# A change to a kernel

A Trainium2 kernel in raw Bass. Each change is traced through the code before it is run; then its result is given, and at the end why.

## The inputs

From the reference program:

~~~python
D_MODEL = 1024
BATCH = 1
SEQ = 512
DEPTH = 2
DEC_BATCH = 1
DEC_SEQ = 32
PAST_LEN = 256
CHUNK = 64
HEAD_DIM = 64
H_A = 8
H_B = 4
H_C = 16
D_A = H_A * HEAD_DIM
D_B = H_B * 2 * HEAD_DIM
D_C = H_C * HEAD_DIM
IN_AB = 3 * D_A + 3 * D_B
IN_C = 3 * D_C + H_C
A_LEFT_CHUNKS = 8
A_PAST = A_LEFT_CHUNKS * CHUNK
A_BAND = A_PAST + CHUNK
REL_CLIP = 128
D_FF = 2816
N_SUB = 3
MACARON_W = 0.5
Q_BLOCK = 128
EPS = 1e-6
NEG_INF = -1e30
FORGET_BIAS_INIT = 3.0
ATTN_SCALE = HEAD_DIM ** -0.5
kernel_name = 'hybrid_chunk_stream_encoder_step'
_drawn_inputs = setup_inputs
def setup_inputs(seed: int = 0) -> dict:
    key = jax.random.key(seed)
    ks = jax.random.split(key, 32)
    n_even = (DEPTH + 1) // 2
    n_odd = DEPTH // 2
    a_win = min(A_PAST, PAST_LEN)
    def nrm(k, shape, s):
        return jax.random.normal(k, shape, jnp.float32) * s
    return {
        'x_prompt': nrm(ks[0], (BATCH, SEQ, D_MODEL), 1.0),
        'x_sample': nrm(ks[1], (DEC_BATCH, DEC_SEQ, D_MODEL), 1.0),
        'c_prompt': nrm(ks[2], (BATCH, D_MODEL), 1.0),
        'c_sample': nrm(ks[3], (DEC_BATCH, D_MODEL), 1.0),
        'cache_a_k': nrm(ks[4], (n_even, DEC_BATCH, a_win, H_A, HEAD_DIM), 1.0),
        'cache_a_v': nrm(ks[5], (n_even, DEC_BATCH, a_win, H_A, HEAD_DIM), 1.0),
        'cache_b_k': nrm(ks[6], (n_even, DEC_BATCH, PAST_LEN, H_B, 2 * HEAD_DIM), 1.0),
        'cache_b_v': nrm(ks[7], (n_even, DEC_BATCH, PAST_LEN, H_B, 2 * HEAD_DIM), 1.0),
        'cache_c_k': nrm(ks[8], (n_odd, DEC_BATCH, PAST_LEN, H_C, HEAD_DIM), 1.0),
        'cache_c_v': nrm(ks[9], (n_odd, DEC_BATCH, PAST_LEN, H_C, HEAD_DIM), 1.0),
        'cache_c_logf': jax.nn.log_sigmoid(FORGET_BIAS_INIT + nrm(ks[10], (n_odd, DEC_BATCH, PAST_LEN, H_C), 1.0)),
        'w_ada': nrm(ks[11], (DEPTH, D_MODEL, 3 * N_SUB * D_MODEL), 0.1 * D_MODEL ** -0.5),
        'b_ada': nrm(ks[12], (DEPTH, 3 * N_SUB * D_MODEL), 0.02),
        'norm_pre': 1.0 + nrm(ks[13], (DEPTH, N_SUB, D_MODEL), 0.05),
        'norm_post': 1.0 + nrm(ks[14], (DEPTH, N_SUB, D_MODEL), 0.05),
        'ffn_w_gate': nrm(ks[15], (DEPTH, 2, D_MODEL, D_FF), D_MODEL ** -0.5),
        'ffn_w_up': nrm(ks[16], (DEPTH, 2, D_MODEL, D_FF), D_MODEL ** -0.5),
        'ffn_w_down': nrm(ks[17], (DEPTH, 2, D_FF, D_MODEL), D_FF ** -0.5),
        'w_in_ab': nrm(ks[18], (n_even, D_MODEL, IN_AB), D_MODEL ** -0.5),
        'w_out_ab': nrm(ks[19], (n_even, D_A + D_B, D_MODEL), (D_A + D_B) ** -0.5),
        'relpos_a': nrm(ks[20], (n_even, H_A, 2 * REL_CLIP + 1), 0.2),
        'lambda_b': nrm(ks[21], (n_even, 4, HEAD_DIM), 0.1),
        'subln_b': 1.0 + nrm(ks[22], (n_even, 2 * HEAD_DIM), 0.05),
        'w_in_c': nrm(ks[23], (n_odd, D_MODEL, IN_C), D_MODEL ** -0.5),
        'b_f': FORGET_BIAS_INIT + nrm(ks[24], (n_odd, H_C), 0.5),
        'w_out_c': nrm(ks[25], (n_odd, D_C, D_MODEL), D_C ** -0.5),
    }
def setup_inputs(seed=0):
    import zlib
    import numpy as np
    out = dict(_drawn_inputs(seed))
    spreads = {}
    factors = {'relpos_a': 2.927}
    for name, (base, spread) in spreads.items():
        noise = np.random.default_rng([zlib.crc32(name.encode()), seed]).standard_normal(out[name].shape)
        drawn = base * np.exp(spread * noise) if base else spread * noise
        out[name] = __import__('jax').numpy.asarray(drawn.astype(out[name].dtype))
    for name, factor in factors.items():
        out[name] = (out[name] * factor).astype(out[name].dtype)
    return out
~~~

## The kernel

This version passes the check below. Parts that the changes do not touch are left out, as marked.

~~~python
from contextlib import ExitStack
import numpy as np
import concourse.bass as bass
from concourse import mybir
F32 = mybir.dt.float32
F32R = mybir.dt.float32r
I32 = mybir.dt.int32
ALU = mybir.AluOpType
ACT = mybir.ActivationFunctionType
AX = mybir.AxisListType
P = 128
DM = 1024
KT = DM // P
SEQ, DEC, PAST = 512, 32, 256
TOK = SEQ + DEC
HALF = TOK // 2
# ... lines 17 to 19 left out
QT = SEQ // P
D_FF = 2816
FT = D_FF // P
HD = 64
# ... lines 24 to 28 left out
PSLOTS = 4
NRAW, NREG = 4, 3
KIND = ["ffn", "ab", "ffn", "ffn", "c", "ffn"]
# ... lines 32 to 49 left out
SCORE_STEPS = {0: 2, 2: 2, 4: 4, 8: 2}
TURN_STEPS = {"a": (4, 8, 11), "c": (4, 8, 11), "b": (5, 9, 11), None: (4, 8, 11)}
GU_JOBS = {0: {f: 4 + i for i, f in enumerate((4, 6, 8, 10, 12, 14, 16, 18))},
# ... lines 53 to 72 left out
        self.order = []
# ... lines 74 to 137 left out
    for j, kind in enumerate(KIND):
# ... lines 139 to 179 left out
def program(nc, ins, outs):
# ... lines 181 to 198 left out
    rel_scratch = nc.dram_tensor("rel_scratch", (8, P, 384), F32, kind="Internal").ap()
# ... lines 200 to 214 left out
    with ExitStack() as ctx:
        def sem(name):
            return ctx.enter_context(nc.semaphore(name))
        cursor = [((nc.sbuf_base + 63) // 64) * 64]
        def sb_at(name, shape, dt, offset):
            return nc.alloc_sbuf_tensor_at(name, shape, dt, offset=offset)
        def size(shape):
            return int(np.prod(shape[1:])) * 4
        def sb(name, shape, dt=F32):
            t = sb_at(name, shape, dt, cursor[0])
            cursor[0] += (size(shape) + 31) // 32 * 32
            return t
# ... lines 227 to 229 left out
        x = sb("x", [P, KT, TOK])
        h_at = cursor[0]
        h_hi = sb("h_hi", [P, KT, TOK], F32R)
        lo_at = cursor[0]
        h_lo = sb("h_lo", [P, KT, TOK], F32R)
        y = sb_at("y", [P, KT, TOK], F32, h_at)
        pre = sb_at("pre", [P, KT, TOK], F32, lo_at)
        work_at = cursor[0]
        work = sb("work", [P, 2, TOK])
# ... lines 239 to 244 stand in the diff
        acc = sb("acc", [P, 2, JOB])
        rstd = sb_at("rstd", [P, 2, HALF], F32, acc_at)
        root = sb_at("root", [P, 2, 2, GT], F32, acc_at + size([1, 2, HALF]))
        q_c = sb_at("q_c", [P, 2, GT], F32, acc_at + size([1, 2, HALF]) + size([1, 2, 2, GT]))
        assert size([1, 2, HALF]) + size([1, 6, GT]) <= size([1, 2, JOB])
        ident = sb("ident", [P, P])
# ... lines 251 to 272 left out
        union = cursor[0]
        act_hi = sb("act_hi", [P, FT, TOK], F32R)
        act_lo = sb("act_lo", [P, FT, TOK], F32R)
        end = cursor[0]
        assert end <= nc.sbuf_usable_end, (end, nc.sbuf_usable_end)
        slot_hi = {("r", i): w_hi[:, i] for i in range(NREG)}
        slot_lo = {("r", i): w_lo[:, i] for i in range(NREG)}
        def slots(kind, n, at, cols=P):
            for i in range(n):
                hl = sb_at(f"{kind}_slot{i}", [P, 2, KT, cols], F32R, at + i * size([1, 2, KT, cols]))
                slot_hi[kind, i], slot_lo[kind, i] = hl[:, 0], hl[:, 1]
            return at + n * size([1, 2, KT, cols])
        assert slots("l", 2, lo_at) <= lo_at + size([1, KT, TOK])
        assert slots("x", 3, union + size([1, FT + 10, TOK])) <= end
        slots("e", 3, union + 2 * size([1, KT, TOK]))
# ... lines 288 to 301 left out
        x_nat = sb_at("x_nat", [P, QT + 1, DM], F32, union)
        rows_at = union + size([1, QT + 1, DM])
        c_rows = sb_at("c_rows", [16, P], F32, rows_at)
        norm_rows = sb_at("norm_rows", [96, P], F32, rows_at + 512)
        ada_rows = sb_at("ada_rows", [72, 2, P], F32, rows_at + 1024)
        lam_in = sb_at("lam_in", [P, 4, HD], F32, rows_at + 2048)
        rel_in = sb_at("rel_in", [8, 257], F32, rows_at + 3072)
        rel_rev = sb_at("rel_rev", [8, 384], F32, rows_at + 3072 + 1056)
        start_at = rows_at + 3072 + 1056 + 1536
        start_w = sb_at("start_w", [P, JOB_U * len(START), 2, JOB], F32, start_at)
        silu_at = start_at + size([1, JOB_U * len(START), 2, JOB])
        silu_pad = sb_at("silu_pad", [P, P + 32 * KT], F32, silu_at)
        silu_first = silu_pad[:, 0:P]
        silu_w = silu_pad[:, P:].rearrange("p (k c) -> p k c", c=32)
        sel4 = sb_at("sel4", [P, 2], F32, silu_at + size([1, P + 32 * KT]))
        assert silu_at + size([1, P + 32 * KT + 2]) <= end
# ... lines 318 to 325 stand in the diff
        ck_nat = sb("ck_nat", [P, 2, 2, P])
        cv_nat = sb("cv_nat", [P, 2, 2, P])
        ckT = sb("ckT", [P, 2, PAST])
        probs = sb("probs", [P, PSLOTS, SEQ])
# ... lines 330 to 332 left out
        mixer_top = cursor[0]
        rel_bias = sb("rel_bias", [P, 8, 2 * P])
        dist = sb("dist", [P, SEQ])
        b_nat = sb("b_nat", [P, 4, QT + 1, P])
        assert cursor[0] <= nc.sbuf_usable_end, (cursor[0], end)
        dist_i = sb_at("dist_i", [P, SEQ], I32, mixer_top + 8 * 1024 + 2048)
        cursor[0] = mixer_top
        dk_b = sb("dk_b", [P, 2, 2, SEQ + PAST + DEC])
# ... lines 341 to 343 left out
        logf = sb("logf", [16, TOK])
        decay = sb("decay", [16, SEQ + PAST + DEC])
        assert cursor[0] <= nc.sbuf_usable_end, (cursor[0], end)
        z_t = sb_at("z_t", [16, TOK], F32, mixer_top)
        e_t = sb_at("e_t", [16, TOK], F32, mixer_top + 2176)
        u_t = sb_at("u_t", [16, TOK], F32, mixer_top + 2 * 2176)
        l_t = sb_at("l_t", [16, TOK], F32, mixer_top + 3 * 2176)
        ones16 = sb_at("ones16", [16, TOK], F32, mixer_top + 4 * 2176)
        lin = ctx.enter_context(nc.psum_tensor("lin", [P, 4, 512], F32))
        ps_s = ctx.enter_context(nc.psum_tensor("ps_s", [P, 2, 512], F32))
        ps_t = ctx.enter_context(nc.psum_tensor("ps_t", [P, 512], F32))
        ps_o = ctx.enter_context(nc.psum_tensor("ps_o", [P, 512], F32))
        def pair(a):
            return lin[:, 2 * a:2 * a + 2, 0:HALF]
        def bank(b):
            return lin[:, b, 0:HALF]
        def half(a):
            return slice(a * HALF, (a + 1) * HALF)
        def groups(a):
            return ((0, slice(0, HALF)),) if a == 0 else ((0, slice(HALF, SEQ)), (1, slice(SEQ, TOK)))
# ... lines 364 to 423 left out
        h_lo_done = sem("h_lo_done")
        acc_step = sem("acc_step")
        acc_folded = sem("acc_folded")
        job_summed = sem("job_summed")
# ... lines 428 to 433 stand in the diff
        cache_v = [sem(f"cache_v{k}") for k in range(2)]
        kv_stored = [sem(f"kv_stored{k}") for k in range(2)]
        lf_stored = sem("lf_stored")
        s_ps = sem("s_ps")
        s_added = sem("s_added")
# ... lines 439 to 495 left out
        off = {"ab": dict(s=0, tr=0, pv=0, ot=0, inv=0, comb=0, ev=0), "c": dict(counts["ab"][9])}
        off["c"]["ev"] = 27
        off["c"]["ot"] += 8
        class Stage:
            def __init__(self, kind, st):
# ... lines 501 to 503 left out
                self.par = (st - 1) % 2 if st >= 1 else None
                self.new = st % 2 if st < 8 else None
# ... lines 506 to 508 left out
                self.order = [(t, hh) for t in (3, 2, 1, 0, QT) for hh in (0, 1)]
            def at(self, key):
                return off[self.kind][key] + counts[self.kind][self.st][key]
            def ev(self):
                return off[self.kind]["ev"] + (3 + 3 * self.st if self.st else 3)
# ... lines 514 to 518 left out
        def stages(emit, kind, after_first=None):
            emit(Stage(kind, 0))
            if after_first is not None:
# ... lines 522 to 524 left out
        def settle(eng):
            eng.sem_inc(settled, 1)
        def next_unit(st):
            return U["q", st.j, st.st + 1, 0] if st.st < 7 else U["o", st.j, 0] if st.st == 7 else None
        def split_next(half_split, st, s):
            if st.new is not None and s >= 0 and s % 4 < 2 and s < 10:
                k = s // 4 + 1 + ahead(st)
# ... lines 532 to 537 stand in the diff
            if ahead(st):
                return {0: range(6), 1: (6,), 2: (7,), 4: (8,), 6: (9,), 8: (10,), 10: (11,)}.get(s, ())
            return (s,) if s < LIN_STEPS else ()
        def evac_steps(st):
            return (1, 4, 12) if ahead(st) else (4, 8, 12)
        def tr_plan(st):
            lag = 3 if st.att == "b" else 2
            found = []
            for s in range(STEPS + 2):
                j = s - lag
                if st.att is not None and 0 <= j < 10 and (st.att != "b" or j % 2):
                    found.append((s, "probs"))
                if st.new is not None and s in TURN_STEPS[st.att]:
                    found.append((TURN_STEPS[st.att].index(s), "turn"))
            return found
        def turn_bank(st, i):
            return ps_o if st.st == 0 and i == 1 else ps_t
        nat_first = [(a, t) for t in (0, 1) for a in (0, 1)]
        nat_last = [(a, t) for t in (2, 3, QT) for a in (0, 1)]
        nat_turns = [(src, a, t) for t in (2, 3, QT) for src in "xy" for a in (0, 1)]
        def first_bank(n):
            return (lin[:, 0, :], lin[:, 2, :], ps_t, ps_o)[n]
        def turn_to(n):
            return (lin[:, 1, :], ps_s[:, 1, :], lin[:, 0, :], lin[:, 2, :], ps_t, ps_o,
                    lin[:, 3, :], lin[:, 1, :], ps_s[:, 1, :], ps_t, lin[:, 0, :], lin[:, 2, :])[n]
        def turn_of(src, n):
            a, t = nat_last[n]
            return nat_turns.index((src, a, t))
        def end_cols(j, a):
            return slice(0, 2 * P) if j + 1 == NSUB else half(a)
        def late_tokens(buf, base, t):
            flat = buf[:].rearrange("p a b n -> p (a b n)") if len(buf.shape) == 4 else buf[:].rearrange("p a n -> p (a n)")
            c = base + t * P - HALF
            return flat[:, c:c + rows(t)]
        def keys(t):
            return (t + 1) * P if t < QT else PAST + DEC
        def rows(t):
            return P if t < QT else DEC
        def score_bank(j, t):
            at = keys(1) if t == 0 else 0
            return ps_s[0:rows(t), j % 2, at:at + keys(t)]
# ... lines 579 to 594 left out
        def adds(j, a, m):
            before = sum(2 * (KT - 1 - len(APART[k])) for k in KIND[:j])
            order = item_order(KIND[j])
            return before + sum(0 < q < APART[KIND[j]][0] for q, _ in order[:order.index((m, a)) + 1])
        def slot_before(j, a, m):
            order = item_order(KIND[j])
# ... lines 601 to 618 left out
        def _(sp):
# ... lines 620 to 627 left out
            def load(name, src, cols=P):
# ... lines 629 to 632 left out
                sp.dma_start(raw[:, u["slot"], 0:u["tiles"], 0:cols], src).then_inc(raw_in[u["slot"]], 16)
# ... lines 634 to 644 left out
            for k, src in enumerate((norm_pre, norm_post)):
                sp.dma_start(norm_rows[48 * k:48 * k + 48, :],
                             src.rearrange("l s (k p) -> (l s k) p", p=P)).then_inc(const_in, 16)
# ... lines 648 to 659 left out
            for j, kind in enumerate(KIND):
# ... lines 661 to 675 left out
                else:
                    if kind == "c":
                        load(("f", j), wfl_d, 16)
                    for st in range(8):
# ... lines 680 to 684 left out
                        if kind == "ab" and st == 0:
                            sp.wait_ge(rel_spread, 16)
                            sp.wait_ge(unit_done, ws.after(("d", 0, 7, 2)))
                            for hd in range(8):
                                src = bass.AP(rel_scratch.tensor, 384 * P * hd + P - 1, [[384 - 1, P], [1, 2 * P]])
                                sp.dma_start(rel_bias[:, hd, :], src).then_inc(rel_loaded, 16)
# ... lines 691 to 705 left out
            for par in range(2):
                sp.wait_ge(kv_stored[par], 64 * 8)
            sp.wait_ge(lf_stored, 32)
        @block.gpsimd
        def _(pool):
            nc.gpsimd.memset(silu_pad[:], 0.0).then_inc(silu_zero, 1)
            pool.dma_start(bf_col[:], b_f.rearrange("a h -> h a")).then_inc(bf_in, 16)
            nc.gpsimd.memset(ident[:], 0.0).then_inc(pool_const, 1)
# ... lines 714 to 725 left out
            pool.dma_start(lam_in[:].rearrange("p a d -> p (a d)"),
                           lambda_b[0].rearrange("(o a) d -> o (a d)", o=1).broadcast_to([P, 4 * HD])).then_inc(lam_landed, 16)
# ... lines 728 to 797 left out
            def kv(st):
                if st.st < 8:
# ... lines 800 to 802 left out
                    pool.dma_start(ck_nat[:, st.new], cache_in[n][0][st.tile_of(0)]).then_inc(cache_k[st.new], 16)
                    pool.dma_start(cv_nat[:, st.new], cache_in[n][1][st.tile_of(0)]).then_inc(cache_v[st.new], 16)
                    if n == "c":
# ... lines 806 to 815 left out
                        for hh in range(2 if st.st else 0):
                            pool.dma_start(dk_b[:, st.new, hh, :],
                                           dec_rows[2 * st.tile_of(0) + hh].broadcast_to([P, SEQ + PAST + DEC])
                                           ).then_inc(dk_in[st.new], 16)
                    pool.wait_ge(tr_out, st.at("tr") + (counts[st.kind][st.st + 1]["tr"] - counts[st.kind][st.st]["tr"]))
                    settle(pool)
                    for src, (dp, ds) in zip((k_nat, v_nat), kv_out[n]):
                        pool.dma_start(dp[st.tile_of(0)], src[:, st.new, 0:QT, :]).then_inc(kv_stored[st.new], 16)
                        pool.dma_start(ds[st.tile_of(0)], src[0:DEC, st.new, QT, :]).then_inc(kv_stored[st.new], 16)
# ... lines 825 to 847 left out
        def _(pe):
# ... lines 849 to 990 left out
            def head_bank(j, kind, a, i, name):
# ... lines 992 to 1009 left out
                else:
                    pe.wait_ge(kv_evac, Stage(kind, 0).ev() - 3 + k + 1)
# ... lines 1012 to 1028 left out
            def gate_up(j):
                base = ITEMS * ffn_index(j)
                sums_at = {f + 2: n for f, n in GU_JOBS[j].items()}
# ... lines 1032 to 1038 left out
            def project(j, kind):
# ... lines 1040 to 1042 left out
                for part, group in enumerate(groups_of):
                    for i, (name, halves) in enumerate(group):
# ... lines 1045 to 1059 left out
                        src = (act_hi, act_lo) if kind == "ffn" else (o_hi, o_lo)
# ... lines 1061 to 1077 left out
            nc.tensor.transpose(ps_s[:, 0, 16:112], norm_rows[:], ident[0:96, 0:96]).then_inc(const_tr, 1)
            nc.tensor.transpose(ps_s[:, 1, 0:72], ada_rows[:, 0, :], ident[0:72, 0:72])
            nc.tensor.transpose(ps_s[:, 1, 72:144], ada_rows[:, 1, :], ident[0:72, 0:72]).then_inc(const_tr, 1)
            pe.wait_ge(x_in, 32)
            for m in range(KT):
# ... lines 1083 to 1086 left out
                nc.tensor.transpose(lin[:, 2 * (m % 2) + 1, 0:DEC], x_nat[0:DEC, QT, m * P:(m + 1) * P],
                                    ident[0:DEC, 0:DEC]).then_inc(xt_ps, 1)
# ... lines 1089 to 1107 left out
            def turn_forget():
                pe.wait_ge(fl_done, FL_DECAY)
                for t in range(QT + 1):
                    m = nc.tensor.transpose(ps_s[0:rows(t), 0, 16 * t:16 * t + 16],
                                            logf[:, t * P:t * P + rows(t)], ident[0:16, 0:16])
                m.then_inc(fl_ps, 1)
                for t in range(QT + 1):
                    t0 = t * P if t < QT else SEQ + PAST
                    m = nc.tensor.transpose(ps_s[0:rows(t), 1, 16 * t:16 * t + 16],
                                            decay[:, t0:t0 + rows(t)], ident[0:16, 0:16])
                m.then_inc(fl_ps, 1)
            def stage(st):
                order = st.order
                att = st.att
                evs = st.ev()
                lag = 3 if att == "b" else 2
                def lin_chunk(s, part_half):
# ... lines 1125 to 1127 left out
                    if part == 0 and part_half == 0:
                        pe.wait_ge(lo_done, u["idx"] + 1)
                        pe.wait_ge(kv_evac, evs + (0, 0 if st.st == 1 else -1, 1)[k])
                    kt = 2 * part + part_half
                    w_h, w_l = slot_hi[u["hl"]], slot_lo[u["hl"]]
                    for n, (w, mv) in enumerate(((w_h, h_hi), (w_h, h_lo), (w_l, h_hi))):
                        for a in range(2):
                            m = nc.tensor.matmul(lin[:, 2 * out + a, 0:HALF], w[:, kt, :], mv[:, kt, half(a)],
                                                 start=kt == 0 and n == 0, stop=kt == KT - 1 and n == 2)
                    if kt == KT - 1:
                        m.then_inc(unit_done, 1)
                        steps[0] += 1
                        assert ws.count[u["name"], 0] == steps[0], u["name"]
                def turn(i):
                    new, base = st.new, st.at("tr")
                    if st.st == 0 and i == 0:
# ... lines 1144 to 1150 stand in the diff
                    n = tr_plan(st).index((i, "turn"))
                    if turn_bank(st, i) is ps_t:
                        wait_tr(base + (1 if st.st == 0 and i == 2 else n))
                    if i < 2:
                        for t in range(QT):
                            m = nc.tensor.transpose(turn_bank(st, i)[:, t * P:(t + 1) * P], src[:, t * P:(t + 1) * P],
# ... lines 1157 to 1163 stand in the diff
                    m.then_inc(tr_ps, 1)
# ... lines 1165 to 1195 stand in the diff
                    if att == "b":
                        pe.wait_ge(comb_done, st.at("comb") + q + 1)
                    else:
                        pe.wait_ge(exp_done, st.at("s") + j + 1)
                    wait_tr(st.at("tr") + tr_plan(st).index((j + lag, "probs")))
                    if t == QT:
                        settle(pe)
                    if t < QT:
                        for b in range(t + 1):
                            m = nc.tensor.transpose(ps_t[:, b * P:(b + 1) * P], probs[:, slot, b * P:(b + 1) * P], ident[:])
                    else:
                        for b in range(2):
                            nc.tensor.transpose(ps_t[:, b * P:b * P + DEC], probs[0:DEC, slot, b * P:(b + 1) * P],
                                                ident[0:DEC, 0:DEC])
                        m = nc.tensor.transpose(ps_t[0:DEC, 2 * P:2 * P + DEC], probs[0:DEC, slot, PAST:PAST + DEC],
                                                ident[0:DEC, 0:DEC])
                    m.then_inc(tr_ps, 1)
                def values(j, q):
                    t, hh = order[j]
                    r, par = rows(t), st.par
# ... lines 1216 to 1218 left out
                    if t == QT:
                        pe.wait_ge(cache_v[par], 16 * (st.same_att + 1))
                    out = ps_o[0:r, (q % 2) * P:(q % 2) * P + P]
                    n = t + 1 if t < QT else 3
                    for b in range(n):
                        if t < QT:
                            lhs, rhs = probsT[:, q % 2, b, :], v_nat[:, par, b, :]
                        elif b < 2:
                            lhs, rhs = probsT[:, q % 2, b, 0:DEC], cv_nat[:, par, b, :]
                        else:
                            lhs, rhs = probsT[0:DEC, q % 2, b, 0:DEC], v_nat[0:DEC, par, QT, :]
                        m = nc.tensor.matmul(out, lhs, rhs, start=b == 0, stop=b == n - 1)
                    m.then_inc(pv_done, 1)
                def turn_inverse(n):
                    t = order[2 * n][0]
# ... lines 1234 to 1238 left out
                def pair_values(n):
                    t = order[2 * n][0]
                    r, par = rows(t), st.par
                    pe.wait_ge(tr_out, st.at("tr") + tr_plan(st).index((2 * n + 1 + lag, "probs")) + 1)
                    if t == QT:
                        pe.wait_ge(cache_v[par], 16 * (st.same_att + 1))
                    c = slice((n % 2) * P, (n % 2) * P + r)
                    blocks = t + 1 if t < QT else 3
                    for b in range(blocks):
                        for hh in (0, 1):
                            hs = slice(HD * hh, HD * hh + HD)
                            if t < QT:
                                lhs, rhs = v_nat[:, par, b, hs], probsT[:, hh, b, :]
                            elif b < 2:
                                lhs, rhs = cv_nat[:, par, b, hs], probsT[:, hh, b, 0:DEC]
                            else:
                                lhs, rhs = v_nat[0:DEC, par, QT, hs], probsT[0:DEC, hh, b, 0:DEC]
                            m = nc.tensor.matmul(ps_o[hs, c], lhs, rhs, start=b == 0, stop=b == blocks - 1)
                    m.then_inc(pv_done, 1)
                def turn_normed(hd, out, out_dec):
                    pe.wait_ge(b_scaled, hd + 1)
                    if hd == 0:
                        pe.wait_ge(kv_evac, evs)
# ... lines 1262 to 1266 left out
                    nc.tensor.transpose(out_dec, b_nat[0:DEC, hd, QT, :], ident[0:DEC, 0:DEC]).then_inc(ot_ps, 1)
                if st.st == 0:
                    head(st.j, st.kind)
                    if st.kind == "c":
                        pe.wait_ge(var_done, 2 * st.j + 2)
                        pe.wait_ge(fl_in, 16)
                        for t in range(2):
                            m = nc.tensor.transpose(ps_s[0:16, 0, t * P:(t + 1) * P], clf_nat[:, t, :], ident[:])
# ... lines 1275 to 1278 left out
                for s in range(STEPS + 2):
                    if st.new is not None:
# ... lines 1281 to 1287 left out
                    if st.st == 8:
                        for m, k in OUT_PART[st.kind].get(s, ()):
                            if k == 0:
                                pe.wait_ge(kv_evac, evs)
# ... lines 1292 to 1299 left out
                    j = s - lag - 1
                    if att == "b" and 0 <= j < 10 and j % 2:
                        values(j, j // 2)
                    if att != "b" and 0 <= j < 10 and j % 2:
# ... lines 1304 to 1310 stand in the diff
                    if att == "b" and st.st == 8 and s in (0, 2, 4):
                        turn_normed(s // 2, lin[:, 2, :], lin[:, 3, 0:DEC])
                    if att == "b" and st.st == 8 and s == STEPS + 1:
                        turn_normed(3, ps_s[:, 0, :], ps_s[:, 1, 0:DEC])
            for j, kind in enumerate(KIND):
# ... lines 1316 to 1321 left out
                else:
                    stages(stage, kind)
                    pe.wait_ge(o_lo_done, off["c"]["ot"] if kind == "ab" else off["c"]["ot"] + 40)
                    pe.wait_ge(kv_evac, Stage(kind, 8).ev())
                project(j, kind)
            last = NSUB - 1
            for n, (src, a, t) in enumerate(nat_turns):
# ... lines 1329 to 1340 left out
                for k in range(4):
                    m = nc.tensor.transpose(turn_to(n)[0:rows(t), k * P:(k + 1) * P],
                                            (x if src == "x" else y)[:, 4 * a + k, t * P:t * P + rows(t)], ident[:])
                m.then_inc(nat_ps, 1)
        @block.scalar
        def _(act):
            def split(name):
# ... lines 1348 to 1353 left out
                dst = slot_hi[u["hl"]]
                nc.scalar.activation(w_all(dst, u["tiles"]), raw_all(u, dst), ACT.Copy).then_inc(hi_done, 1)
# ... lines 1356 to 1363 left out
            def take(j, m, a):
# ... lines 1365 to 1367 left out
                src = bank(2 * (m % 2) + a)
                gated = j + 1 < NSUB
                if m == 0:
                    act.wait_ge(mean_done, 2 + 2 * j)
                    dst = sums[:, a, 0:2, :]
                    act.wait_ge(job_coef, JOB_POS[6 * j + 5] + 1)
                else:
# ... lines 1375 to 1379 left out
                    dst = square_slot(i)
# ... lines 1381 to 1401 left out
            def rstd_out(j, a):
                act.wait_ge(spread_done, rstd_at(j, a, 1))
                nc.scalar.activation(rstd[:, a, :], root_bank(j, a, 1), ACT.Copy).then_inc(rstd_done, 1)
# ... lines 1405 to 1559 left out
            def project_mixer(j, kind):
                act.wait_ge(s_ps, off["c"]["s"] * (1 if kind == "ab" else 2))
                act.wait_ge(pv_done, off["c"]["pv"] + (40 if kind == "c" else 0))
                for par in range(2):
                    act.wait_ge(kv_stored[par], 256 * (1 + (kind == "c")))
# ... lines 1565 to 1572 left out
            def project_ffn(j):
                names = [("d", j, m, c) for m, c in down_units()]
                load_table(2 * j + 1, ACT.Sqrt)
                for i, (m, c) in enumerate(down_units()):
# ... lines 1577 to 1596 left out
            def rows_of(i):
                act.wait_ge(rows_ps, i + 1)
                nc.scalar.activation(start_rows(i), start_bank(i)[:, :], ACT.Copy).then_inc(rows_out, 1)
# ... lines 1600 to 1603 left out
            for a in (0, 1):
                act.wait_ge(var_done, a + 1)
                nc.scalar.activation(root[:, a, 1, :], mean_c[:, a, :], ACT.Sqrt, bias=eps[:, 0:1]).then_inc(std_done, 1)
            hidden(0, 0, range(0, 4))
# ... lines 1608 to 1614 stand in the diff
                hidden(j, 1, range(KT))
                if st.kind == "c":
                    split(("q", j, 1, 0))
                    forget_act()
                for k in range(3):
                    evac(k, 1)
                if st.kind == "ab":
# ... lines 1622 to 1627 stand in the diff
                act.wait_ge(fl_done, 3)
                nc.scalar.activation(e_t[:], e_t[:], ACT.Exp).then_inc(fl_act, 1)
                act.wait_ge(fl_done, 5)
                nc.scalar.activation(l_t[:], u_t[:], ACT.Ln).then_inc(fl_act, 1)
            def stage(st):
                order, att = st.order, st.att
                plan_t = tr_plan(st)
# ... lines 1635 to 1644 stand in the diff
                    if i < 2:
                        if i == 0:
                            act.wait_ge(kv_stored[st.new], 64 * st.same_new)
                        dst = (v_nat if i else k_nat)[:, st.new, 0:QT, :].rearrange("p t n -> p (t n)")
                        nc.scalar.activation(dst, turn_bank(st, i)[:, :], ACT.Copy).then_inc(tr_out, 1)
                    else:
                        nc.scalar.activation(k_nat[0:DEC, st.new, QT, :], ps_t[0:DEC, 0:P], ACT.Copy)
                        nc.scalar.activation(v_nat[0:DEC, st.new, QT, :], ps_t[0:DEC, P:2 * P], ACT.Copy)
                        nc.scalar.activation(ckT[:, st.new, :], ps_t[:, 2 * P:4 * P], ACT.Copy).then_inc(tr_out, 1)
                def empty_probs(j, q, lag):
                    t = order[j][0]
# ... lines 1656 to 1658 left out
                    dst = probsT[:, q % 2]
                    if t < QT:
                        nc.scalar.activation(dst[:, 0:t + 1, :].rearrange("p b n -> p (b n)"),
                                             ps_t[:, 0:(t + 1) * P], ACT.Copy).then_inc(tr_out, 1)
                    else:
                        nc.scalar.activation(dst[:, 0:2, 0:DEC],
                                             ps_t[:, 0:2 * P].rearrange("p (b n) -> p b n", b=2)[:, :, 0:DEC], ACT.Copy)
                        nc.scalar.activation(dst[0:DEC, 2, 0:DEC], ps_t[0:DEC, 2 * P:2 * P + DEC], ACT.Copy)\
                            .then_inc(tr_out, 1)
                def exps(j):
                    t = order[j][0]
                    r, n = rows(t), keys(t)
# ... lines 1671 to 1674 left out
                def inv_copy(q):
                    r = rows(order[2 * q][0])
                    act.wait_ge(pv_done, st.at("pv") + q + 1)
                    nc.scalar.activation(inv_t[:, q % 2, 0:r], ps_o[:, (2 + q % 2) * P:(2 + q % 2) * P + r], ACT.Copy)\
                        .then_inc(inv_out, 1)
                def out_hi(q):
                    t = order[2 * q][0]
                    r = rows(t)
                    act.wait_ge(o_read, st.at("pv") + q + 1)
                    nc.scalar.activation(o_hi[:, st.tile_of(-1), t * P:t * P + r], o_nat[:, q % 2, 0:r], ACT.Copy)\
                        .then_inc(o_hi_done, 1)
                def b_square(q):
                    t = order[2 * q][0]
                    r = rows(t)
                    act.wait_ge(o_read, st.at("pv") + q + 1)
                    act.wait_ge(b_sq_done, 5 * st.tile_of(-1) + q)
# ... lines 1691 to 1697 stand in the diff
                    b_root(0, 3)
                for s in range(STEPS + 2):
                    if att == "b" and st.st == 8 and s in (0, 2, 4):
                        normed_hi(s // 2, lin[:, 2, :], lin[:, 3, 0:DEC])
                    if att == "b" and st.st == 8 and s == 13:
                        nc.scalar.activation(warm[:, 2:3], eps[:, 0:1], ACT.Sqrt)
                    if st.new is not None:
                        if s == 12 and att == "b":
                            empty_turn(2)
                        if s in evac_steps(st):
                            evac(evac_steps(st).index(s))
                        if s == 12 and att != "b":
                            empty_turn(2)
                    if st.st == 8 and s in (3, 6):
                        split(("o", st.j, s // 3))
                    if st.st == 8 and s == 11:
                        act.wait_ge(s_ps, st.at("s") + 10)
# ... lines 1715 to 1725 left out
                    if 0 <= j < 10 and j % 2 and att == "b":
                        b_square(j // 2)
                    if st.new is not None and s in TURN_STEPS[att][0:2]:
                        empty_turn(TURN_STEPS[att].index(s))
# ... lines 1730 to 1735 stand in the diff
                heads = b_sq[:, h0:h1, :].rearrange("p h t -> p (h t)")
                nc.scalar.activation(heads, heads, ACT.Sqrt, scale=1.0 / P, bias=eps[:, 0:1]).then_inc(b_std, 1)
            def normed_hi(hd, src, src_dec):
                act.wait_ge(ot_ps, 2 * hd + 1)
                nc.scalar.activation(o_hi[:, 4 + hd, 0:SEQ], src, ACT.Copy).then_inc(o_hi_done, 1)
                act.wait_ge(ot_ps, 2 * hd + 2)
                nc.scalar.activation(o_hi[:, 4 + hd, SEQ:TOK], src_dec, ACT.Copy).then_inc(o_hi_done, 1)
            def empty_forget():
                for n, (dst, k) in enumerate(((lf_nat, 0), (dqT, 1))):
                    act.wait_ge(fl_ps, 2 + n)
                    nc.scalar.activation(dst[:, 0:QT, :], ps_s[:, k, 0:64].rearrange("p (t h) -> p t h", h=16),
                                         ACT.Copy).then_inc(fl_act, 1)
                    nc.scalar.activation(dst[0:DEC, QT, :], ps_s[0:DEC, k, 64:80], ACT.Copy).then_inc(fl_act, 1)
            for j, kind in enumerate(KIND):
# ... lines 1750 to 1759 left out
        def _(dve):
            def split(name):
# ... lines 1762 to 1764 left out
                nc.vector.tensor_tensor(w_all(w_l, u["tiles"]), raw_all(u, w_l),
                                        w_all(w_h, u["tiles"]).bitcast(F32), ALU.subtract).then_inc(lo_done, 1)
# ... lines 1767 to 1801 left out
            def fold(nth):
                dve.wait_ge(acc_step, 16 * nth + 16)
                step(nc.vector.tensor_tensor(acc[0:HD, 0, :], acc[0:HD, 0, :], acc[HD:P, 0, :], ALU.add))
                nc.vector.tensor_tensor(acc[HD:P, 0, :], acc[0:HD, 1, :], acc[HD:P, 1, :], ALU.add).then_inc(acc_folded, 1)
            def coefs(n):
                j, kind, tiles = coef_of(n)
                par = j % 2
# ... lines 1809 to 1813 left out
                if JOB_POS[n] < len(START):
                    src = start_cols(n).rearrange("p (k g) -> p k g", g=2)
                else:
                    src = job_sums[:]
                    parts = job_bank(n)[:, :].rearrange("p (k g q) -> p k g q", k=JB, g=2)
                    step(nc.vector.tensor_reduce(src, parts, AX.X, ALU.add))
                if kind == 0:
                    nc.vector.tensor_tensor(co_shift[:, par, tiles, :], src, bias, ALU.add).then_inc(job_coef, 1)
# ... lines 1822 to 1926 left out
            def edge(j):
                dve.wait_ge(sq_done, last_before(j, KT - 1, 0) + 1)
                dve.wait_ge(mean_done, 2 + 2 * j + 1)
                nc.vector.memset(work[:, 0, TOK - GRAIN:TOK], 0.0).then_inc(edge_done, 1)
                nc.vector.tensor_tensor(sums[:, 0, 2, 2 * P:HALF], sums[:, 0, 0, 2 * P:HALF],
                                        work[:, 1, 2 * P:HALF], ALU.add).then_inc(edge_done, 1)
# ... lines 1933 to 2118 left out
            for m in range(KT + 1):
                if m < KT:
                    dve.wait_ge(xt_ps, m + 1)
                    nc.vector.tensor_copy(x[:, m, 0:SEQ], lin[:, 2 * (m % 2), :])
                    nc.vector.tensor_copy(x[:, m, SEQ:TOK], lin[:, 2 * (m % 2) + 1, 0:DEC]).then_inc(x_copied, 1)
# ... lines 2124 to 2163 left out
            def first_stage(st):
                j = st.j
                if st.kind == "c":
                    forget_gate()
                else:
                    new_root(j - 1, 1)
                    second_half(j)
                    dve.wait_ge(rel_loaded, 16 * 8)
                    dve.wait_ge(pool_const, 12)
                    step(nc.vector.memset(rel_bias[0:HD, :, 2 * P - HD:2 * P], NEG))
                    step(nc.vector.tensor_copy(dist[:], dist_i[:]))
                    step(nc.vector.scalar_tensor_tensor(dist[:], dist[:], -1.0, dist[:], ALU.mult, ALU.max))
                    step(nc.vector.memset(dist[0:HD, SEQ - HD:SEQ], 1e35))
# ... lines 2177 to 2182 stand in the diff
                def add_bias(j):
                    t, hh = order[j]
                    r, n = rows(t), keys(t)
                    dst = probs[0:r, j % PSLOTS, :]
                    src = score_bank(j, t)
                    dve.wait_ge(s_ps, st.at("s") + (j + 3 if t == 1 else j + 1))
# ... lines 2189 to 2191 left out
                    if att == "a":
                        hd = 2 * st.tile_of(-1) + hh
                        near = 2 * P if 0 < t < QT else P if t == 0 else P + DEC
                        if n > near:
                            nc.vector.tensor_scalar(dst[:, 0:n - near], src[:, 0:n - near], rel_bias[0:r, hd, 0:1],
                                                    None, ALU.add)
                        lo = 0 if t else P
                        i = nc.vector.tensor_tensor(dst[:, n - near:n], src[:, n - near:n],
                                                    rel_bias[0:r, hd, lo:lo + near], ALU.add)
                    elif att == "b":
                        d0 = SEQ - P - (t * P if t < QT else PAST)
                        i = nc.vector.scalar_tensor_tensor(dst[:, 0:n], dist[0:r, d0:d0 + n],
                                                           neg_slope[0:r, bass.ds(st.tile_of(-1), 1)],
                                                           src[:, 0:n], ALU.mult, ALU.add)
                    else:
                        hd = 2 * st.tile_of(-1) + hh
                        k0 = 0 if t < QT else SEQ
                        if j == 0:
                            dve.wait_ge(dk_in[st.par], 32 * (st.same_att - 3))
                        if j == 8 and ahead(st):
                            dve.wait_ge(dk_rest, 32)
                        i = nc.vector.scalar_tensor_tensor(dst[:, 0:n], src[:, 0:n], dqT[0:r, t, bass.ds(hd, 1)],
                                                           dk_b[0:r, st.par, hh, k0:k0 + n], ALU.add, ALU.subtract)
                    i.then_inc(s_added, 1)
                    dve.wait_ge(s_added, st.at("s") + j + 1)
                    if att == "c":
                        nc.vector.tensor_tensor(dst[:, n - r:n], dst[:, n - r:n], causal[0:r, 0:r], ALU.add)\
# ... lines 2219 to 2222 left out
                def invert(j):
# ... lines 2224 to 2231 left out
                    nc.vector.tensor_copy(inv_wide[0:r, n % 2, :].rearrange("p (h d) -> p h d", h=2),
                                          pair.broadcast_to([r, 2, HD])).then_inc(inv_spread, 1)
                def combine(q):
                    t = order[2 * q][0]
                    r, n = rows(t), keys(t)
# ... lines 2237 to 2243 left out
                def take(q):
                    t = order[2 * q][0]
                    r = rows(t)
# ... lines 2247 to 2254 left out
                def out_lo(q):
                    t = order[2 * q][0]
                    r = rows(t)
                    dve.wait_ge(o_hi_done, st.at("ot") + q + 1)
                    c = slice(t * P, t * P + r)
                    nc.vector.tensor_tensor(o_lo[:, st.tile_of(-1), c], o_nat[:, q % 2, 0:r],
                                            o_hi[:, st.tile_of(-1), c].bitcast(F32), ALU.subtract).then_inc(o_lo_done, 1)
                if st.st == 0:
                    first_stage(st)
# ... lines 2264 to 2269 stand in the diff
                    if 0 <= j < 10:
                        invert(j)
                        if att == "b" and j % 2:
                            combine(j // 2)
# ... lines 2274 to 2291 left out
            def b_inverse(h0, h1):
                heads = b_sq[:, h0:h1, :].rearrange("p h t -> p (h t)")
                dve.wait_ge(b_std, 1 + h0 // 3)
                nc.vector.reciprocal(heads, heads).then_inc(b_inv, 1)
                dve.wait_ge(b_inv, 2 + h0 // 3)
            def b_scale(hd, t):
                r = rows(t)
# ... lines 2299 to 2302 left out
            def normed_lo(hd, src, src_dec):
                dve.wait_ge(o_hi_done, 20 + 2 * hd + 1)
                nc.vector.tensor_tensor(o_lo[:, 4 + hd, 0:SEQ], src, o_hi[:, 4 + hd, 0:SEQ].bitcast(F32),
                                        ALU.subtract).then_inc(o_lo_done, 1)
                dve.wait_ge(o_hi_done, 20 + 2 * hd + 2)
                nc.vector.tensor_tensor(o_lo[:, 4 + hd, SEQ:TOK], src_dec, o_hi[:, 4 + hd, SEQ:TOK].bitcast(F32),
                                        ALU.subtract).then_inc(o_lo_done, 1)
# ... lines 2310 to 2380 left out
~~~

## The check

Each version is built for the chip and then run in the instruction-level simulator with its race detector on. The run must end, and the outputs must be finite and agree with the reference within bounds. A version can fail by a data race, a semaphore race, a deadlock, NaN or inf, wrong values, a read of memory that it has not written, or a refusal by the build. The simulator fills memory that was never written with NaN and refuses most reads of bytes that still belong to an earlier tile.

## Change 1, to the kernel above

~~~diff
--- before.py
+++ after.py
@@ -239,6 +239,7 @@
         inv_wide = sb_at("inv_wide", [P, 2, P], F32, work_at)
         sums_at = cursor[0]
         sums = sb("sums", [P, 2, 3, HALF])
+        xy_at = cursor[0]
         xy = sb("xy", [P, TOK])
         mean_c = sb("mean_c", [P, 2, GT])
         acc_at = cursor[0]
@@ -318,8 +319,16 @@
         cursor[0] = union
         o_hi = sb("o_hi", [P, KT, TOK], F32R)
         o_lo = sb("o_lo", [P, KT, TOK], F32R)
-        qT = sb("qT", [P, 2, TOK])
-        kT = sb("kT", [P, 2, TOK])
+        qT = sb("qT", [P, TOK])
+        kT = sb("kT", [P, TOK])
+        split_q = size([1, SEQ])
+        q_hi = [sb_at("q_hi0", [P, SEQ], F32R, cursor[0]), sb_at("q_hi1", [P, SEQ], F32R, sums_at + 2 * split_q)]
+        q_lo = [sb_at("q_lo0", [P, SEQ], F32R, cursor[0] + split_q), sb_at("q_lo1", [P, SEQ], F32R, work_at + size([1, 2, P]))]
+        k_hi = [sb_at("k_hi0", [P, SEQ], F32R, sums_at), sb_at("k_hi1", [P, SEQ], F32R, xy_at)]
+        k_lo = [sb_at("k_lo0", [P, SEQ], F32R, sums_at + split_q), sb_at("k_lo1", [P, SEQ], F32R, acc_at)]
+        qk_dec = sb_at("qk_dec", [P, 2, 2, DEC], F32, work_at + size([1, 2, P]) + split_q)
+        cursor[0] += 2 * split_q
+        assert size([1, 2, P]) + split_q + size([1, 2, 2, DEC]) <= size([1, 2, TOK]) and 3 * split_q <= size([1, 2, 3, HALF])
         vT = sb("vT", [P, TOK])
         k_nat = sb("k_nat", [P, 2, QT + 1, P])
         v_nat = sb("v_nat", [P, 2, QT + 1, P])
@@ -428,6 +437,8 @@
         job_coef = sem("job_coef")
         coef = sem("coef")
         kv_evac = sem("kv_evac")
+        qk_hi_done = sem("qk_hi_done")
+        qk_lo_done = sem("qk_lo_done")
         tr_ps = sem("tr_ps")
         tr_out = sem("tr_out")
         cache_k = [sem(f"cache_k{k}") for k in range(2)]
@@ -532,6 +543,8 @@
                 u = next_unit(st) if s >= 8 else st.unit(k) if k < 3 else None
                 if u is not None:
                     half_split(u, s % 4)
+        def qk_stage(st):
+            return st.st + (8 if st.kind == "c" else 0)
         def ahead(st):
             return st.kind == "c" and st.st == 1
         def lin_steps(st, s):
@@ -1144,7 +1157,7 @@
                         pe.wait_ge(pre_done, 2 * KT * (st.j + 1))
                     if i == 0:
                         pe.wait_ge(kv_evac, evs + 1)
-                        src = kT[:, new, :]
+                        src = kT[:, :]
                     elif i == 1:
                         pe.wait_ge(kv_evac, evs + 2)
                         src = vT[:, :]
@@ -1157,7 +1170,7 @@
                                                     ident[:])
                     else:
                         pe.wait_ge(cache_k[new], 16 * (st.same_new + 1))
-                        nc.tensor.transpose(ps_t[0:DEC, 0:P], kT[:, new, SEQ:TOK], ident[:])
+                        nc.tensor.transpose(ps_t[0:DEC, 0:P], kT[:, SEQ:TOK], ident[:])
                         nc.tensor.transpose(ps_t[0:DEC, P:2 * P], vT[:, SEQ:TOK], ident[:])
                         for c in range(2):
                             m = nc.tensor.transpose(ps_t[:, (2 + c) * P:(3 + c) * P], ck_nat[:, new, c, :], ident[:])
@@ -1165,31 +1178,32 @@
                 def wait_tr(n):
                     pe.wait_ge(tr_out, n)
                 def scores(j):
-                    t, hh = order[j]
-                    par, r = st.par, rows(order[j][0])
-                    hs = slice(HD * hh, HD * hh + HD)
-                    q0 = t * P if t < QT else SEQ
+                    t, par = order[j][0], st.par
+                    heads = (slice(0, HD), slice(HD, P))
                     if j == 0:
                         if ahead(st):
                             pe.wait_ge(fl_act, 6)
                         pe.wait_ge(kv_evac, evs)
+                        pe.wait_ge(qk_lo_done, 2 * qk_stage(st))
                         pe.wait_ge(tr_out, st.at("tr"))
                         pe.wait_ge(rstd_done, 2 * st.j)
                         pe.wait_ge(y_norm_v, y_norms(st.j, 0, -1)[1])
                     if j >= 2 and t != 0:
-                        pe.wait_ge(s_added, st.at("s") + j - 1)
-                    lhs = qT[hs, par, q0:q0 + r]
-                    if t == QT:
-                        settle(pe)
+                        pe.wait_ge(s_added, st.at("s") + j)
                     if t < QT:
-                        m = nc.tensor.matmul(score_bank(j, t), lhs, kT[hs, par, 0:keys(t)],
-                                             start=True, stop=True)
-                    else:
-                        out = score_bank(j, t)
+                        for n, (q, k) in enumerate(((q_hi, k_hi), (q_lo, k_hi), (q_hi, k_lo))):
+                            for hh, hs in enumerate(heads):
+                                m = nc.tensor.matmul(score_bank(j + hh, t), q[par][hs, t * P:(t + 1) * P],
+                                                     k[par][hs, 0:keys(t)], start=n == 0, stop=n == 2)
+                                if n == 2:
+                                    m.then_inc(s_ps, 1)
+                        return
+                    settle(pe)
+                    for hh, hs in enumerate(heads):
+                        out, lhs = score_bank(j + hh, t), qk_dec[hs, 1, par, :]
                         nc.tensor.matmul(out[:, 0:PAST], lhs, ckT[hs, par, :], start=True, stop=True)
-                        m = nc.tensor.matmul(out[:, PAST:PAST + DEC], lhs, kT[hs, par, SEQ:TOK],
-                                             start=True, stop=True)
-                    m.then_inc(s_ps, 1)
+                        nc.tensor.matmul(out[:, PAST:PAST + DEC], lhs, qk_dec[hs, 0, par, :],
+                                         start=True, stop=True).then_inc(s_ps, 1)
                 def transpose_probs(j, q):
                     t = order[j][0]
                     slot = (j - 1 if att == "b" else j) % PSLOTS
@@ -1304,7 +1318,7 @@
                         turn_inverse(j // 2)
                         pair_values(j // 2)
                     if s in SCORE_STEPS:
-                        for i in range(SCORE_STEPS[s]):
+                        for i in range(0, SCORE_STEPS[s], 2):
                             scores(s + i)
                     if st.new is not None and s in TURN_STEPS[att]:
                         turn(TURN_STEPS[att].index(s))
@@ -1608,7 +1622,7 @@
             split(("g", 0, 0))
             rows_of(2)
             rows_of(3)
-            def first_stage(st, evac, empty_turn):
+            def first_stage(st, evac, empty_turn, split_qk):
                 j = st.j
                 for k in range(3):
                     evac(k, 0)
@@ -1622,6 +1636,8 @@
                     split(("q", j, 1, 0))
                 for i in range(3):
                     empty_turn(i)
+                split_qk(0)
+                split_qk(2)
                 if st.kind == "c":
                     split(("q", j, 1, 1))
             def forget_act():
@@ -1635,10 +1651,18 @@
                 def evac(k, a=None):
                     halves = (0, 1) if a is None else (a,)
                     act.wait_ge(unit_done, ws.count[("q", st.j, st.st, k), halves[-1]])
-                    dst = (kT[:, st.new, :], vT[:], qT[:, st.new, :])[k]
+                    if k != 1 and a != 1 and qk_stage(st) > 0:
+                        act.wait_ge(qk_lo_done, 2 * qk_stage(st) - 1 + k // 2)
+                    dst = (kT[:, :], vT[:], qT[:, :])[k]
                     src = pair((0, 1, 0)[k]) if a is None else bank((0, 2, 3)[k])
                     nc.scalar.activation(two(dst) if a is None else dst[:, half(a)], src, ACT.Copy,
                                          scale=HD ** -0.5 if k == 2 else 1.0).then_inc(kv_evac, 1)
+                def split_qk(k):
+                    src, hi = (kT, k_hi) if k == 0 else (qT, q_hi)
+                    if st.st > 0:
+                        act.wait_ge(s_ps, st.at("s"))
+                    nc.scalar.activation(qk_dec[:, k // 2, st.new, :], src[:, SEQ:TOK], ACT.Copy)
+                    nc.scalar.activation(hi[st.new][:], src[:, 0:SEQ], ACT.Copy).then_inc(qk_hi_done, 1)
                 def empty_turn(i):
                     n = plan_t.index((i, "turn"))
                     act.wait_ge(tr_ps, st.at("tr") + n + 1)
@@ -1691,7 +1715,7 @@
                     nc.scalar.activation(o_nat[0:r, 0, :], b_nat[0:r, st.tile_of(-1), t, :], ACT.Square,
                                          accum_out=b_sq[0:r, st.tile_of(-1), t:t + 1]).then_inc(b_sq_done, 1)
                 if st.st == 0:
-                    first_stage(st, evac, empty_turn)
+                    first_stage(st, evac, empty_turn, split_qk)
                     return
                 lag = 3 if att == "b" else 2
                 if st.kind == "ab" and st.st == 7:
@@ -1730,6 +1754,10 @@
                     if s < 10:
                         exps(s)
                     split_next(half_split, st, s)
+                    if st.new is not None and s == evac_steps(st)[0]:
+                        split_qk(0)
+                    if st.new is not None and s == evac_steps(st)[2]:
+                        split_qk(2)
             def b_root(h0, h1):
                 act.wait_ge(b_sq_done, 5 * h1)
                 act.wait_ge(b_inv, 1)
@@ -2177,6 +2205,13 @@
                     nc.vector.memset(b_sq[:], 1.0).then_inc(b_inv, 1)
                     dve.wait_ge(b_inv, 1)
                 split(("q", j, 1, int(st.kind == "c")))
+                low_qk(st, 0)
+                low_qk(st, 2)
+            def low_qk(st, k):
+                src, hi, lo = (kT, k_hi, k_lo) if k == 0 else (qT, q_hi, q_lo)
+                dve.wait_ge(qk_hi_done, 2 * qk_stage(st) + 1 + k // 2)
+                nc.vector.tensor_tensor(lo[st.new][:], src[:, 0:SEQ], hi[st.new][:].bitcast(F32), ALU.subtract)\
+                    .then_inc(qk_lo_done, 1)
             def stage(st):
                 order, att = st.order, st.att
                 lag = 3 if att == "b" else 2
@@ -2264,6 +2299,8 @@
                     return
                 lag = 3 if att == "b" else 2
                 for s in range(STEPS + 2):
+                    if st.new is not None and s in (6, 14):
+                        low_qk(st, 0 if s == 6 else 2)
                     if st.st == 8 and s in (4, 7, 12):
                         split(("o", st.j, {4: 1, 7: 2, 12: 3}[s]))
                     j = s - 2
~~~

### Trace

1. The diff, in order.
 - `xy_at` names the address of `xy`.
 - `qT` and `kT` lose their parity axis. `q_hi`, `q_lo`, `k_hi`, `k_lo` ([P, 512] F32R) and `qk_dec` are added, partly over `work`, `sums`, `xy` and `acc`.
 - Semaphores `qk_hi_done` and `qk_lo_done`, and helper `qk_stage`, are added.
 - `turn` reads the single `kT`.
 - `scores` handles two heads per call, with three products for prompt tiles and `qk_dec` for decode. Its loop now steps by 2.
 - ACT: `first_stage` calls `split_qk`, `evac` gains a wait, `split_qk` is new, and the stage loop calls it at `evac_steps(st)[0]` and `[2]`.
 - DVE: `low_qk` is new, called in `first_stage` and at s = 6 and 14.

2. Placement. `split_q` = 2048 bytes. `work` is 4352 bytes: `inv_wide` takes 0..1024, `q_lo1` 1024..3072, `qk_dec` 3072..3584. `sums` is 6528 bytes: `k_hi0` 0..2048, `k_lo0` 2048..4096, `q_hi1` 4096..6144. `xy` is 2176 bytes and holds `k_hi1`. The existing assertion makes `acc` at least 2176 bytes, so `k_lo1` fits. In the union the old q/k took 8704 bytes and the new buffers take 2·2176 + 4096 = 8448, which moves `mixer_top` down by 256 bytes. `dist_i` follows `mixer_top`. Space closes.

3. Do the overlays meet live normalisation data? The parity 0 split in stage 0 comes after all `evac(k, 1)`, whose `unit_done` needs the finished h. Low parts are issued after `new_root` and `second_half` on DVE. Before the projection, ACT waits `s_ps` for all scores, so writes of squares follow the last score reads; `edge` follows `sq_done`. Pool's uses of `xy` and `acc` are mostly in left-out lines, so nothing is decided there. The printed lines show no collision.

4. Counts. Each stage 0..7 gives two increments on `qk_hi_done` and two on `qk_lo_done`, 16 per mixer. `qk_stage` is `st.st`, plus 8 for "c". Stage 1 scores wait for 2, stage 8 for 16, stage 1 of "c" for 18. `low_qk` in stage 0 waits 1 then 2, in stage 7 15 then 16. The new wait in `evac` at stage 1 is 1 for k = 0 and 2 for k = 2, which are the previous low parts. These close.

5. Reuse of split buffers. Stage n writes parity n%2, last read by the scores of stage n-1. `act.wait_ge(s_ps, st.at("s"))` covers every score before stage n. The DVE low write follows `qk_hi_done`, so it inherits that order. `kT` is also read by PE in turns 0 and 2; ACT has passed `empty_turn(2)`, which waits on `tr_ps`, before the next stage's `evac(0)`. WAR closes.

6. Scores in PSUM. A pair j, j+1 fills banks 0 and 1. For j = 2 the wait is `s_added` at+2, so adds 0 and 1 are finished. For j = 4 it is at+4, for j = 8 at+8. Tile t = 0 (j = 6, 7) uses columns 256..384 without a wait, while `add_bias` for t = 1 waits `s_ps` j + 3: add 4 waits for 7, add 5 for 8. The increments on the n == 2 products arrive in the order head 0, head 1, so each bank is idle when read. The heads use different row groups but different banks, as the Trainium skill on PSUM collisions requires. Each bank's own group starts once and its products add. F32R operands pair with F32R, and decode pairs fp32 with fp32. This closes.

7. Progress. PE at s = 4 needs adds 2 and 3, which need score pair 2 already issued at s = 2. DVE at s = 6 needs the high part of K, which ACT produces at s = 4, or s = 1 for `ahead`. PE at s = 8 needs add 7, reachable after that. The call at s = 14 needs `STEPS + 2` above 14; the value of `STEPS` is left out, so it is not decided here.

8. Does `split_qk` have its input? The write on ACT is `nc.scalar.activation(two(dst) ..., src, ACT.Copy, ...).then_inc(kv_evac, 1)`. The read on ACT is `nc.scalar.activation(hi[st.new][:], src[:, 0:SEQ], ACT.Copy)` with `src` = `qT` or `kT`, and the decode copy reads `src[:, SEQ:TOK]`. The only wait inside `split_qk` is on `s_ps`. No wait on `kv_evac` is present. This is a read after write on one engine.

9. Could another wait carry that order? For K in stages with `att` "a" or ordinary "c": `evac(0)` at s = 4, then `empty_turn(0)` at s = 4 waits on `tr_ps`, and PE's turn 0 waited for `kv_evac` evs + 1. The K split at the end of s = 4 is then ordered.
 For `att` "b", `TURN_STEPS` is (5, 9, 11): `evac(0)` and `split_qk(0)` are both in s = 4, while `empty_turn(0)` comes in s = 5. `exps(4)` needs scores and adds, and PE issues those before turn 0. No printed path reaches evs + 1.
 For `ahead`, `evac(0)` and the split are both in s = 1, before any turn.

10. For Q the gap is in every stage. `evac(2)` and `split_qk(2)` are both in s = 12. Turn 2 has only the printed waits on `tr_out` and `cache_k`; the `kv_evac` waits are evs + 1 for i = 0 and evs + 2 for i = 1. PE's `lin_chunk` waits for at most evs + 1. The third evacuation, evs + 3, is first demanded by PE in the next stage. In stage 0, `evac(2, 1)` is the sixth `kv_evac` of its mixer, evs + 3 again, while the following turns require at most evs + 2. `split_qk(2)` therefore reads `qT` from a write that no printed wait has confirmed.

11. Does ACT's queue order suffice? The Trainium skill on VectorE says a same-engine read after write is not made safe by queue order, and reports a stale read of a ScalarE accumulator output by the next op. The kernel also guards such pairs: `b_square` waits on `b_sq_done`, its own engine's semaphore, before rewriting `o_nat`; `b_root` waits `b_sq_done` before reading `b_sq`; `add_bias` waits `s_added` on DVE before touching `dst` again. Instructions may stand between `evac(2, 1)` and the split in stage 0 (`empty_turn` copies), which can make the values right by timing, but they give no semaphore order. The suspicion stands.

12. The remaining edges. `low_qk` reads `src` and `hi` after `qk_hi_done`, which follows both evacuation and split in ACT order. `qk_dec` is copied before the incremented instruction in the strict FIFO and PE waits for the low part. The dropped second `settle(pe)` removes only an increment of `settled`; its wait lines, if any, are left out.

13. Weighing. Space, counts, bank use and buffer reuse close. The unclosed place is the ACT read of `qT` after `evac(2)`, first met in stage 0 of "ab", with the K reads of "b" stages and the `ahead` stage behind it. It is present on every schedule as a missing order, and a race detector that tracks completion should report it before values matter. The open value of `STEPS` is a smaller risk of a hang. The forecast is a data race.

Verdict before the run: it fails with a data race (chance of passing: 32 in 100).

### Result

The version failed with a data race.

~~~text
RaceCondition: Single-core race (core 0)
READ(qT_111) without proper synchronization with prior op WRITE(qT_111) which is Activation instruction #318, but this READ is only synchronized with Activation instructions through #317.
Prior Instruction I-22543 : ACT Activation wait:S[qk_lo_done]>=2 out=[dt.float32@qT_111_set:[[544, 128], [1, 544]]] in=[dt.float32@lin_set:[[2048, 128], [512, 2], [1, 272]], 0, 0.125, 0] func=ActivationFunctionType.Copy  update:S[kv_evac]++1
Current Instruction I-22551 : ACT Activation wait:S[s_ps]>=0 out=[dt.float32@qk_dec_121_set+96:[[128, 128], [1, 32]]] in=[dt.float32@qT_111_set+512:[[544, 128], [1, 32]], 0, 1, 0] func=ActivationFunctionType.Copy 
~~~

## Trying a fix

Step 10 found this: in `split_qk(2)`, #318 is `evac(2)` writing `qT_111`. The wait `qk_lo_done` >= 2 and offset +96 place it in stage 1 of "ab". Each split must wait for its own `kv_evac` count; one wait inside `split_qk` also mends step 9's K reads.

~~~diff
--- before.py
+++ after.py
@@ -1662,4 +1662,5 @@
                     if st.st > 0:
                         act.wait_ge(s_ps, st.at("s"))
+                    act.wait_ge(kv_evac, st.ev() + k + 1)
                     nc.scalar.activation(qk_dec[:, k // 2, st.new, :], src[:, SEQ:TOK], ACT.Copy)
                     nc.scalar.activation(hi[st.new][:], src[:, 0:SEQ], ACT.Copy).then_inc(qk_hi_done, 1)
~~~

Before stage n's last evacuations `kv_evac` stands at `st.ev()`, stage 0 included, since its first halves give three. K is then +1 and Q +3, both issued earlier on ACT, so the new wait cannot block. It precedes both copies. The remaining risk is what this fault hid: the parity 1 overlays on `sums` and `work`, and whether s = 14 lies inside `range(STEPS + 2)`. Neither is settled by printed lines, but a pass is more likely than not. Chance of passing: 66 in 100.

The patched version passed the check.

The run confirms the wait inside `split_qk`, though not on a chip. It cures the fault: ACT knows the evacuation complete before either copy, and PE's products are untouched. For K in "a" and ordinary "c" stages turn 0 already gave that order, so the wait is redundant there. It is redundant in stage 0 too, for K by turn 0 and for Q by turn 2, so the try's "Each split must wait for its own `kv_evac` count" is too strict. Given up is only running the split before its evacuation completes. The K reads of step 9 were not tested alone, so that gap stays unproven. No other printed place needs mending.

## Why change 1 failed

Queue order does not order a same-engine read after a write on ACT; the message and the Trainium skill on VectorE say so. Before the change these lines had no such pair: PE alone read `qT`, after waiting on `kv_evac`.

Chip harm is unclear. The skill measured stale reads for Vector pairs and a ScalarE accumulator operand, and says one intervening Vector op removed the Vector case. Here `empty_turn(2)` intervenes.

The trace in hindsight. The forecast before the run was right. Step 8, and step 10 for the stages after stage 0, decided it.

Step 13 is false where it says "first met in stage 0 of "ab"": the message names stage 1.

Step 10's "For Q the gap is in every stage" is false for stage 0, and so is step 11's claim that the `empty_turn` copies there give no semaphore order. PE's turn 2 in stage 0 waits for `tr_out` at `base + 1`, which `empty_turn(0)` raises after `evac(2, 1)` in ACT's queue. ACT's `empty_turn(2)` then waits on `tr_ps` for that turn, so before `split_qk(2)` ACT is synchronised with its own instructions past `evac(2, 1)`. The message counts in this way, "through #317".

The K gaps in "b" and `ahead` stages (step 9) are plausible, not run alone. Step 7's doubt about `STEPS` and step 3's about left-out uses of the overlays are settled for the simulator by the patched version, which passed.

To carry over. When a change adds an ACT instruction that reads what an earlier ACT instruction wrote, look for a wait that shows the write complete. It may be on the writer's own semaphore at the writer's count or a later one, or a chain through another engine that starts at the write or at a later ACT compute instruction. Check that a nearby cross-engine wait really reaches that far.
